# A change to a kernel

A Trainium2 kernel in Tile. Each change is traced through the code before it is run; then its result is given, and at the end why.

## The inputs

From the reference program:

~~~python
D_MODEL = 1024
BATCH = 1
SEQ = 512
DEPTH = 2
DEC_BATCH = 8
DEC_SEQ = 1
PAST_LEN = 1024
PAGE_SIZE = 128
N_A_LAYERS = DEPTH // 2
N_B_LAYERS = DEPTH - N_A_LAYERS
D_PLE = 256
EPS = 1e-6
D_RNN = (5 * D_MODEL) // 4
N_RG_BLOCKS = 16
RG_BLOCK = D_RNN // N_RG_BLOCKS
RG_CONV_W = 4
RG_C = 8.0
D_FF = 3 * D_MODEL
FFN_CONV_W = 3
HEAD_DIM = 64
N_HEADS = D_MODEL // HEAD_DIM
N_KV_HEADS = 2
HPG = N_HEADS // N_KV_HEADS
L_CMP = 32
D_CMP = 16
CMP_HIDDEN = 2 * HEAD_DIM
L_SLC = 64
N_SEL = 16
WINDOW = 512
Q_BLOCK = 128
ROPE_THETA = 10000.0
NEG = -1e30
kernel_name = 'hawk_nsa_yoco_decoder_step'
~~~

The reference program's inputs, by name, type and shape:

~~~text
x_prompt: float32 [1, 512, 1024]
x_sample: float32 [8, 1, 1024]
p_prompt: float32 [2, 1, 512, 256]
p_sample: float32 [2, 8, 1, 256]
cache_cmp_kv: float32 [80, 128, 2, 2, 64]
cache_slc_kv: float32 [80, 128, 2, 2, 64]
cache_win_kv: float32 [8, 512, 2, 2, 64]
state_rg_conv: float32 [1, 8, 3, 1280]
state_rg_h: float32 [1, 8, 1280]
state_ffn_conv: float32 [2, 8, 2, 6144]
page_table: int32 [8, 8]
g_mix: float32 [2, 1024]
g_ffn: float32 [2, 1024]
g_ple: float32 [2, 1024]
g_final: float32 [1024]
rg_w_in: float32 [1, 1024, 2560]
rg_conv_w: float32 [1, 4, 1280]
rg_conv_b: float32 [1, 1280]
rg_w_a: float32 [1, 16, 80, 80]
rg_b_a: float32 [1, 16, 80]
rg_w_x: float32 [1, 16, 80, 80]
rg_b_x: float32 [1, 16, 80]
rg_lambda: float32 [1, 1280]
rg_w_out: float32 [1, 1280, 1024]
g_kv: float32 [1024]
w_kv: float32 [1024, 768]
cmp_pos: float32 [32, 2, 64]
cmp_w1: float32 [2, 2048, 128]
cmp_b1: float32 [2, 128]
cmp_w2: float32 [2, 128, 64]
attn_w_qg: float32 [1, 1024, 1072]
attn_w_o: float32 [1, 1024, 1024]
ffn_w_up: float32 [2, 1024, 6144]
ffn_conv_w: float32 [2, 3, 6144]
ffn_conv_b: float32 [2, 6144]
ffn_w_down: float32 [2, 3072, 1024]
ple_w_in: float32 [2, 256, 1024]
ple_w_gate: float32 [2, 1024, 1024]
~~~

## The kernel

This version passes the check below. Parts that the changes do not touch are left out, as marked.

~~~python
from contextlib import ExitStack
import numpy as np
import concourse.bass as bass
import concourse.tile as tile
from concourse import mybir
from concourse._compat import with_exitstack
F32 = mybir.dt.float32
F32R = mybir.dt.float32r
BF = mybir.dt.bfloat16
I32 = mybir.dt.int32
AF = mybir.ActivationFunctionType
OP = mybir.AluOpType
# ... lines 13 to 15 left out
NP = 512
NS = 8
NT = NP + NS
HN = NT // 2
# ... lines 20 to 58 left out
VECS = (("g_mix", 16), ("g_ffn", 16), ("g_ple", 16), ("g_final", 8), ("g_kv", 8), ("rg_conv_w", 40),
# ... lines 60 to 66 left out
def pack(inputs):
# ... lines 68 to 72 left out
    for m in range(10):
        ks = gate_tiles(m)
        lo, hi = m * 128, m * 128 + 128
        for gi, n in enumerate(("rg_w_a", "rg_w_x")):
            for ki, k in enumerate(ks):
                o = GOFF[m] + (gi * len(ks) + ki) * 128
                for b in range(lo // 80, (hi - 1) // 80 + 1):
                    c0, c1 = max(lo, b * 80), min(hi, b * 80 + 80)
                    p0, p1 = max(k * 128, b * 80), min(k * 128 + 128, b * 80 + 80)
                    if p0 < p1:
                        gates[p0 - k * 128:p1 - k * 128, o + c0 - lo:o + c1 - lo] = \
                            a[n][0, b, p0 - b * 80:p1 - b * 80, c0 - b * 80:c1 - b * 80]
# ... lines 85 to 94 left out
def kernel_body(ctx: ExitStack, tc: tile.TileContext, I, O):
# ... lines 96 to 99 left out
    PP = scope.enter_context(tc.tile_pool(name="ps", bufs=1, space=PSUM))
# ... lines 101 to 107 left out
    def MM():
        return PP.tile([128, 2, 512], F32, name="mm", tag="mm", bufs=pbuf["mm"])
    def TR():
        return PP.tile([128, 512], F32, name="tr", tag="tr", bufs=pbuf["tr"])
# ... lines 112 to 119 left out
    def split(src, hi, lo, hi_eng=None, lo_eng=None):
        if hi_eng is None or hi_eng is act:
            act.activation(hi, src, AF.Copy)
# ... lines 123 to 125 left out
    def splits(*items):
        for src, hi, lo in items:
            act.activation(hi, src, AF.Copy)
# ... lines 129 to 149 left out
    def x_block(tb):
        rows = 128 if tb < 4 else NS
        for q in range(0, 8, 4):
            ps = TR()
# ... lines 154 to 159 left out
    def V(name, i=0):
        c = voff[name] + i
        return vec[:, c:c + 1]
# ... lines 163 to 183 left out
    class Stream:
# ... lines 185 to 189 left out
        def add(self, load, cols, views):
            c = len(self.chunks)
            self.chunks.append((load, cols))
            for q, v in enumerate(views):
                self.units.append((c, v, q == len(views) - 1))
# ... lines 195 to 229 left out
    def add_cols(w, K, c0, n):
        wv = w.rearrange("(k p) n -> p k n", p=128)
        def load(raw):
            sp.dma_start(k3(raw[:, :K * 256], K), wv[:, :, c0 + n * 128:c0 + n * 128 + 256])
        ws.add(load, K * 256, [
            (lambda raw, q=q: (k3(raw[:, :K * 256], K)[:, :, q * 128:(q + 1) * 128], K, 128)) for q in range(2)])
    def add_dense(w, K, c0, N):
        for n in range(0, N, 2):
            add_cols(w, K, c0, n)
# ... lines 239 to 275 left out
    def ffn_order():
        o = []
        for c in range(3):
            for jj in range(8):
                o.append(("up", 8 * c + jj))
                if c and jj == 0:
                    o.append(("down", c - 1))
        o.append(("down", 2))
        return o
    def emit_k(ps, h, l, ki, xh, xl, first, last, m=128):
        seq = ((h, xh), (h, xl), (l, xh))
        for q, (w, xx) in enumerate(seq):
            for hf in range(2):
                pe.matmul(ps[:m, hf, 0:HN], w[:, ki, :m], xx[:, hf * HN:(hf + 1) * HN],
                          start=first and q == 0, stop=last and q == 2)
    def dense(N, K, rhs, post, kouter=1, parts=1, m=128, n0=0, mid=None, at=None):
        n = n0
        while n < N:
            g = min(kouter if n == n0 else 1, N - n)
            us = [[ws.take() for _ in range(parts)] for _ in range(g)]
            pss = [MM() for _ in range(g)]
            kk = K // parts
            for k in range(K):
                for a in range(g):
                    h, l = us[a][k // kk][1]
                    emit_k(pss[a], h, l, k % kk, rhs[k][0], rhs[k][1], k == 0, k == K - 1, m)
                if at is not None and k in at:
                    at[k]()
            if mid is not None:
                mid()
            for a in range(g):
                for u, _ in us[a]:
                    ws.done(u)
                post(n + a, pss[a])
            ws.ahead()
            n += g
    class Norm:
# ... lines 313 to 322 left out
        def rstd(self):
            acc = self.acc[:, :NT]
            ps = TR()
            for c in range(5):
                c0 = c * 128 if c < 4 else NT - 128
                pe.matmul(ps[:, 2 * c:2 * c + 2], acc[:, c0:c0 + 128], onesf, start=True, stop=True)
# ... lines 329 to 344 left out
        def bcast(self, y, c0=120):
            r = T()
            ps = TR()
# ... lines 348 to 350 left out
            ps = TR()
            pe.transpose(ps[:, 0:128], y[:, 4:5].to_broadcast([128, 128]), ident)
            act.copy(r[:, NP:NT], ps[:, c0:c0 + NS])
# ... lines 354 to 356 left out
    def make_xg(xj, g):
        h, l = T(F32R), T(F32R)
        act.activation(h[:, :NT], xj, AF.Copy, scale=g)
# ... lines 360 to 396 left out
    def xg_part(j, c0, c1, eng):
        h, l = (t[:, c0:c1] for t in xg[j])
        act.activation(h, x[:, j, c0:c1], AF.Copy, scale=V("g_mix", j))
        if eng is dve:
            dve.scalar_tensor_tensor(l, x[:, j, c0:c1], V("g_mix", j), f32(h), op0=OP.mult, op1=OP.subtract)
        else:
            tm = T()[:, c0:c1]
            eng.tensor_mul(tm, x[:, j, c0:c1], V("g_mix", j).to_broadcast([128, c1 - c0]))
            eng.tensor_sub(l, tm, f32(h))
    with tc.manual_schedule():
# ... lines 407 to 440 left out
        dense(1, 8, xg, lambda n, ps: xps.append(ps))
        dense(2, 8, xg, lambda n, ps: xps.append(ps), n0=1)
        ws.stop = 3
        dense(3, 8, xg, lambda n, ps: xps.append(ps), n0=2, at={1: lambda: rst.append(nm.bcast(y, 0))})
# ... lines 445 to 478 left out
    def post_xr(m, ps):
        xr, xc = T(), T()
        pool.memset(xr[:, 0:3], 0.0)
        evac_scaled(xr[:, 3:3 + NT], ps, rstd)
        act.activation(xc[:, :NT], xr[:, 3:3 + NT], AF.Identity, scale=V("rg_conv_w", 30 + m), bias=V("rg_conv_b", m))
        pool.tensor_copy(st_c[:, :, m], xr[:, NP:NP + 11])
        xq.append((m, xr, xc))
        if m:
            conv_xr()
    def conv_xr():
        m, xr, xc = xq.pop(0)
        for d in (1, 2, 3):
            dve.scalar_tensor_tensor(xc[:, :NP], xr[:, 3 - d:3 - d + NP], V("rg_conv_w", (3 - d) * 10 + m),
                                     xc[:, :NP], op0=OP.mult, op1=OP.add)
        pool.tensor_add(xc[:, NP:NT], xc[:, NP:NT], pre[:, m, :])
        h, l = T(F32R), T(F32R)
        split(xc[:, :NT], h[:, :NT], l[:, :NT])
# ... lines 496 to 503 left out
    def gates(m):
# ... lines 505 to 507 left out
        pr, pi = MM(), MM()
        for gi, ps in enumerate((pr, pi)):
# ... lines 510 to 513 left out
        act.activation(halves(r[:, :NT]), pr[:, :, 0:HN], AF.Sigmoid, bias=V("rg_b_a", m))
        act.activation(halves(i[:, :NT]), pi[:, :, 0:HN], AF.Sigmoid, bias=V("rg_b_x", m))
        xc = T()
        pool.tensor_add(xc[:, :NT], f32(xcs[m][0][:, :NT]), f32(xcs[m][1][:, :NT]))
        pool.tensor_mul(i[:, :NT], i[:, :NT], xc[:, :NT])
        rr[m], xi[m] = r, i
        ws.ahead()
    def decay(m):
        r = rr[m][:, :NT]
        ae = aa[m] = T()
        act.activation(ae[:, :NT], r, AF.Exp, scale=rgs[:, 1, m:m + 1])
        act.activation(r, r, AF.Tanh, scale=rgs[:, 0, m:m + 1])
# ... lines 526 to 556 left out
    SLOTS = ["e0 e1 r0 e2 r1 e3 r2", "e4 r3 e5 r4 e6 r5", "e7 r6 e8 r7 e9 r8 r9",
             "s0 s1 d0 s2 d1 s3 d2 c0 s4 d3 c1 s5 d4 c2", "s6 d5 c3 s7 d6 c4 s8 s9 d7 c5 g0 g1 g2 g3",
# ... lines 559 to 576 left out
    def state_rows(stash, nr, dst):
        w = nr * 10
        ps = TR()
# ... lines 580 to 593 left out
    def ple_in(t):
        ph, pl = [T(F32R) for _ in range(2)], [T(F32R) for _ in range(2)]
        for a in range(2):
            for col, blocks in ((0, [(t[q // 2][:, (q % 2) * 256 + a * 128:(q % 2) * 256 + (a + 1) * 128], 128)
                                     for q in range(4)]),
                                (NP, [(t[2][:NS, a * 128:(a + 1) * 128], NS)])):
                ps = TR()
# ... lines 601 to 606 left out
    def pin_units(pt):
        res = []
        for g in range(2):
            u, (h, l) = ws.take()
            for n in range(4):
                ps = MM()
# ... lines 613 to 617 left out
                res.append(t)
# ... lines 619 to 622 left out
    def into_x(gname, goff, nm, out):
        def post(n, ps):
            xn = x[:, n, :]
            dve.tensor_add(halves(xn), halves(xn), ps[:, :, 0:HN])
            if nm is not None:
                out.append(make_xg(xn, V(gname, goff + n)))
# ... lines 629 to 641 left out
    def ffn(i, xg, rstd, pv, nm, xgn):
# ... lines 643 to 645 left out
        def half(j, ps):
# ... lines 647 to 650 left out
            act.activation(t[:, :NT], up[:, 2:2 + NT], AF.Identity, scale=V("ffn_conv_w", 144 * i + 96 + j), bias=V("ffn_conv_b", 48 * i + j))
            for d in (1, 2):
                dve.scalar_tensor_tensor(t[:, :NP], up[:, 2 - d:2 - d + NP], V("ffn_conv_w", 144 * i + (2 - d) * 48 + j),
# ... lines 654 to 666 left out
        for kind, v in ffn_order():
# ... lines 668 to 672 left out
            else:
# ... lines 674 to 680 left out
                if last:
                    pins.append(pin_units(ple_in(pl)))
                dense(8, 8, rhs, p, n0=4)
        return st
    def ffn_state_out(i, st):
        for q0, n in ((0, 4), (4, 1)):
            ps = TR()
# ... lines 688 to 701 left out
    def ple(i, xg, rstd, pin, after, n0=0, N=8):
# ... lines 703 to 732 left out
    def after0(n):
        xgk.append(make_xg(x[:, n, :], V("g_kv", n)))
# ... lines 735 to 749 left out
    ps = TR()
# ... lines 751 to 757 left out
    act.activation(poshl[:, :, :, 0], posf, AF.Copy)
# ... lines 759 to 763 left out
    def cmp_bias():
        ps = TR()
# ... lines 766 to 773 left out
    def cmp_bias_t(brow):
        ps = TR()
# ... lines 776 to 778 left out
        for j in range(2):
            dve.scalar_tensor_tensor(bias[:, j, 2:3], bias[:, j, 0:1], V("cmp_b1", j), bias[:, j, 1:2],
# ... lines 781 to 784 left out
    def rope(src):
        ps = MM()
        rot = T()
        for hf in range(2):
            pe.matmul(ps[:, hf, 0:HN], rmat, src[:, hf * HN:(hf + 1) * HN], start=True, stop=True)
# ... lines 790 to 798 left out
    def kv_rows(tb):
        ps, t = TR(), T()
        c0 = tb * 128
        for q in range(4):
            pe.transpose(ps[:, q * 128:(q + 1) * 128], kv[2 + q][:, c0:c0 + 128], ident)
        act.copy(t[:, 0:512], ps)
        for q, name in enumerate(("slc_kv_prompt", "win_kv_prompt")):
            sp.dma_start(O[name][0, c0:c0 + 128].rearrange("t j g d -> t (j g d)"), t[:, q * 256:(q + 1) * 256])
# ... lines 807 to 809 left out
    def kv_rows_sample():
        ps = TR()
# ... lines 812 to 819 left out
    def cmp_rows(tb):
        ps, t = TR(), T()
        c0, rows = (tb * 128, 128) if tb < 4 else (NP, NS)
        for q in range(2):
            pe.transpose(ps[:rows, q * 128:(q + 1) * 128], kv[q][:, c0:c0 + rows], ident)
        dve.tensor_copy(t[:rows, 0:256], ps[:rows, 0:256])
        dst = (O["cmp_kv_prompt"][0, c0:c0 + 128].rearrange("t j g d -> t (j g d)") if tb < 4
# ... lines 827 to 838 left out
    NB = 6
# ... lines 840 to 844 left out
    def s1_rows(gr, j, q):
        raw = raws[gr, q]
        for g in range(2):
            t = T()
            (act.copy if g else dve.tensor_copy)(k3(t[:, 0:512], 8), raw[:, :, j, g * 64:(g + 1) * 64])
            gts.setdefault((gr, j), []).append(t)
# ... lines 851 to 861 left out
    def s1_t(gr, j, i):
        h, l = W(), W()
        hv_, lv_ = (q[:, 0:128 * NB].rearrange("p (t q b) -> p t q b", t=2, b=NB) for q in (h, l))
        for b0, n in ((0, 4), (4, 2)):
# ... lines 866 to 868 left out
            ps = TR()
# ... lines 870 to 876 left out
    def s1_m(gr, j, i):
        if j == 0 and i == 0:
            hps[gr] = MM()
        ps = hps[gr][:, j, 0:NH]
        h, l = fls.pop((gr, j, i))
        for n, (t, off) in enumerate(((0, 0), (0, 1), (1, 0), (1, 1))):
            wh, wl = w1(j, off * 8 + t * 4 + i)
            c0 = t * 64 * NB + off * NB
            xh, xl = h[:, c0:c0 + NH], l[:, c0:c0 + NH]
# ... lines 886 to 895 left out
    def s1_out(gr):
# ... lines 897 to 900 left out
        ps = MM()
# ... lines 902 to 962 left out
    with tc.manual_schedule():
# ... lines 964 to 967 left out
        dense(2, 8, xgk, post_kv, kouter=2,
              at={4: root_k, 5: lambda: w1_split(0, 0, 2), 6: seq(bcast_k, lambda: w1_split(0, 2, 4))})
        scope.close()
        PP = scope.enter_context(tc.tile_pool(name="ps", bufs=1, space=PSUM))
        pbuf = dict(mm=2, tr=4)
        s1_raw(0, 0)
        dense(3, 8, xgk, post_kv, n0=2, at={3: lambda: rope_kv(2), 4: lambda: w1_split(1, 0, 2)})
        dense(4, 8, xgk, post_kv, n0=3, at={3: lambda: rope_kv(4), 4: lambda: w1_split(1, 2, 4)})
# ... lines 976 to 981 left out
        dense(6, 8, xgk, post_kv, n0=5, at={4: lambda: s1_t(*steps[0]), 6: lambda: s1_t(*steps[1])})
# ... lines 983 to 990 left out
        for n in range(len(steps)):
# ... lines 992 to 1000 left out
            elif n == 4:
                kv_rows_sample()
            elif n < 10:
# ... lines 1004 to 1006 left out
            if 15 <= n < 23:
                j = n - 15
                xgm.append(make_xg(x[:, j, :], V("g_mix", 8 + j)))
# ... lines 1010 to 1016 left out
        PP = scope.enter_context(tc.tile_pool(name="ps", bufs=1, space=PSUM))
        pbuf = dict(mm=3, tr=2)
        dense(1, 8, xgm, post_g, m=48, at={4: lambda: s1_out(2)})
# ... lines 1020 to 1029 left out
    def gate_t():
        ps = TR()
# ... lines 1032 to 1044 left out
    def qstack(src, e):
        t = T(F32R)
        a, o = slice(e * 64, (e + 1) * 64), slice((1 - e) * 64, (2 - e) * 64)
        act.activation(t[a, :NP], src[a, :NP], AF.Copy)
# ... lines 1049 to 1051 left out
    def cmp_quad(qd):
        g = qd // 2
        ps = TR()
# ... lines 1055 to 1076 left out
    def cmp_t(qd, pr):
        pt = TR()
# ... lines 1079 to 1088 left out
    def post_q(n, ps):
# ... lines 1090 to 1093 left out
        if n == 6:
            for q in range(6):
                qpt.append(W() if q < 4 else T(F32R))
# ... lines 1097 to 1111 left out
    def kstack(g, br, part=None):
        s = kv[2 + 2 * br][g * 64:(g + 1) * 64, :NP]
        own, oth = (slice(q * 64, (q + 1) * 64) for q in (g, 1 - g))
        if not part:
# ... lines 1116 to 1118 left out
            act.activation(h[own, :NP], s, AF.Copy)
            dve.tensor_sub(l[own, :NP], s, f32(h[own, :NP]))
        h, l = kst[br, g]
        if part != 0:
            act.activation(h[oth, :NP], s, AF.Copy)
# ... lines 1124 to 1134 left out
    def sample_k(b):
# ... lines 1136 to 1139 left out
        pss = []
        for q in range(3):
            ps = TR()
# ... lines 1143 to 1151 left out
        prev.append((kh, kl, wh, wl))
# ... lines 1153 to 1188 left out
    def sample_i():
        ps = TR()
# ... lines 1191 to 1206 left out
    def ptiles(src, n, dg):
        res = []
        for q in range(n // 4):
            ps = TR()
# ... lines 1211 to 1218 left out
    def sample_p(part):
        if part == 0:
            ps = TR()
# ... lines 1222 to 1240 left out
    def sample_v(n, part):
# ... lines 1242 to 1247 left out
        ps = TR()
# ... lines 1249 to 1257 left out
        later.append(out)
# ... lines 1259 to 1263 left out
    def sample_o():
        ps = TR()
# ... lines 1266 to 1279 left out
    def scores(h, i):
# ... lines 1281 to 1283 left out
        if i < 2:
            ps = TR() if h < 2 else SC()
# ... lines 1286 to 1295 left out
        else:
            pss = [SC(), SC()]
            for br in range(2):
                for q in range(2):
                    pe.matmul(pss[br][:, 0:n], l, kst[br, g][q][:, 0:n], start=q == 0, stop=False)
                pe.matmul(pss[br][:, i * 128:n], idb, mdb, start=False, stop=True)
            P_[h, i] = [q[:, 0:n] for q in pss], None
# ... lines 1303 to 1342 left out
    def transp(h, i, br):
        p = P_[h, i][0]
        ps = TP[br] = TR()
# ... lines 1346 to 1352 left out
        ps = TP.pop(br)
# ... lines 1354 to 1403 left out
    def wo_split(q):
# ... lines 1405 to 1408 left out
        wo.append((h, l))
# ... lines 1410 to 1417 left out
    def wo_mm(a, js):
        while len(wps) <= a:
            wps.append([SC() if 2 * len(wps) + hf < 3 else TR() for hf in range(2)])
        for j in js:
            h, l = wo[2 * a + j // 4]
            for q, (w, xx) in enumerate(((h, 0), (h, 1), (l, 0))):
                for hf in range(2):
                    pe.matmul(wps[a][hf][:, 0:HN], w[:, j % 4, :], OT[j][xx][:, hf * HN:(hf + 1) * HN],
                              start=j == 0 and q == 0, stop=j == 7 and q == 2)
    def attend(k):
# ... lines 1428 to 1476 left out
        elif WK <= k < WK + 6:
# ... lines 1478 to 1487 left out
        elif k == VS[-1] + 2:
            sample_o()
    dense(7, 8, xgm, post_q)
    def post_q7(n, ps):
# ... lines 1492 to 1494 left out
        act.activation(qst[7][0][:, :NP], t[:, :NP], AF.Copy)
# ... lines 1496 to 1498 left out
    with tc.manual_schedule():
        scope.close()
        PP = scope.enter_context(tc.tile_pool(name="ps", bufs=1, space=PSUM))
        pbuf = dict(mm=2, tr=3, o=1)
        dense(8, 8, xgm, post_q7, n0=7, at={2: lambda: after_q(6), 4: lambda: sample_k(0)})
# ... lines 1504 to 1511 left out
        PP = scope.enter_context(tc.tile_pool(name="ps", bufs=1, space=PSUM))
# ... lines 1513 to 1515 left out
        ps = cmp_quad(3)
# ... lines 1517 to 1542 left out
                qs_[b - 3] = qstack(qr[0], b - 3)
        qrh = qrl = prev = None
        ps_n = TR()
        mm3(ps_n[:, 0:8], qah[:, 0:128], qal[:, 0:128], knh, knl, True, True)
        qah = qal = None
        qpt.clear()
        maskb = cst[:, CMB:CMB + 8]
        sl, pw = W(F32), T()
        for q in range(2):
            dve.tensor_tensor(sl[:, q * 512:(q + 1) * 512].rearrange("p (r k e) -> p r k e", r=4, e=8),
                              ps_sl[q].rearrange("p (r k e) -> p r k e", k=16, e=8),
                              mk[:, 2, :].unsqueeze(1).unsqueeze(3).to_broadcast([128, 4, 16, 8]), op=OP.add)
        dve.tensor_reduce(col(11), ps_w, AX.X, OP.max, negate=True)
        act.activation(pw[:, 0:512], ps_w, AF.Exp, bias=col(11), accum_out=col(12))
        attend(-1)
        for n in range(3):
            v_load(n)
        dve.tensor_mul(mk[:, 3, 0:8], ps_n[:, 0:8], maskb)
        dve.tensor_reduce(col(5), mk[:, 3, 0:8], AX.X, OP.add)
        dve.tensor_reduce(col(6), sl[:, 0:1024], AX.X, OP.max)
        dve.tensor_tensor(col(6), col(6), col(5), op=OP.max)
        dve.tensor_scalar(col(7), col(6), -1.0, None, op0=OP.mult)
        act.activation(sl[:, 0:1024], sl[:, 0:1024], AF.Exp, bias=col(7), accum_out=col(8))
        act.activation(col(9), col(5), AF.Exp, bias=col(7))
        dve.reciprocal(col(13), col(12))
        dve.tensor_mul(col(13), col(13), g128[:, 2:3])
        dve.tensor_scalar(dgs[:, 128:256], ident, col(13), None, op0=OP.mult)
        attend(0)
        dve.tensor_add(col(8), col(8), col(9))
        dve.reciprocal(col(10), col(8))
        dve.tensor_mul(col(10), col(10), g128[:, 1:2])
        dve.tensor_scalar(dgs[:, 0:128], ident, col(10), None, op0=OP.mult)
        dve.tensor_mul(col(9), col(9), col(10))
        dve.tensor_scalar(pn[:, 0:8], maskb, col(9), None, op0=OP.mult)
        ps_sl = ps_w = ps_c = None
        for u in range(1, NU + 6):
            attend(u)
        nm, xgn = Norm(), []
        for a in range(3):
            wo_mm(a, (7,))
        for a in range(3):
            for hf in range(2):
                xc = x[:, a, hf * HN:(hf + 1) * HN]
                dve.tensor_add(xc, xc, wps[a][hf][:, 0:HN])
        ws.ahead()
        for a in range(3):
            xgn.append(make_xg(x[:, a, :], V("g_ffn", 8 + a)))
            nm.add(x[:, a, :])
        wps.clear()
        wo.clear()
    scope.close()
    PP = scope.enter_context(tc.tile_pool(name="ps", bufs=1, space=PSUM))
    pbuf = dict(mm=3, tr=2)
    pvf = ffn_state(1)
    dense(8, 8, OT, into_x("g_ffn", 8, nm, xgn), n0=3)
    OT = None
    rstd = nm.full()
    nm, xgp = Norm(), []
    st = ffn(1, xgn, rstd, pvf, nm, xgp)
    rstd = nm.full()
    ffn_state_out(1, st)
    nmf = Norm()
    yw, ys, fin = {}, [], {}
    hcols = [(0, 256), (256, NT)]
    def after1(n):
        nmf.add(x[:, n, :])
        fin[n] = T()
        act.activation(fin[n][:, :NT], x[:, n, :], AF.Copy, scale=V("g_final", n))
        if n:
            final_t(n - 1)
    def final_t(n, halves_=(0, 1)):
        if not yw:
            for h in range(2):
                for q in range(2):
                    yw[h, q] = W(F32)
            ys.extend([T(), T()])
        t = fin[n]
        q, a = n // 4, slice((n % 4) * 128, (n % 4 + 1) * 128)
        ps = TR()
        for h in halves_:
# ... lines 1623 to 1629 stand in the diff
        if 1 in halves_:
# ... lines 1631 to 1637 stand in the diff
        for k in range(8):
            for q, (w, xx) in enumerate(((h, xgp[k][0]), (h, xgp[k][1]), (l, xgp[k][0]))):
                pe.matmul(ps[:, hf, 0:c1 - c0], w[:, k, :], xx[:, c0:c1], start=k == 0 and q == 0, stop=k == 7 and q == 2)
            if at is not None and k in at:
                at[k]()
    def last_post(n, ps, hf):
        c0, c1 = hcols[hf]
        if n not in zq:
            zq[n], sqs[n], fin[n] = T(), T(), T()
        z, xc = zq[n][:, c0:c1], x[:, n, c0:c1]
        dve.tensor_mul(z, ps[:, hf, 0:c1 - c0], rstd[:, c0:c1])
        act.activation(z, z, AF.Sigmoid)
# ... lines 1650 to 1661 stand in the diff
                      start=n == 6 and q == 0, stop=n == 7 and q == 1 + hf)
    def last_root(hf):
        return nmf.root(k3(ones_ps[hf][:, 0:4 + 2 * hf], 2 + hf)[:, :, 0])
    def last_out(y, hf):
        for q in range(2):
            for t in range(2):
                v = k3(yw[hf, q], 2)[:, t, :]
                if t:
                    act.activation(v, v, AF.Copy, scale=y[:, t:t + 1])
                else:
                    dve.tensor_scalar(v, v, y[:, t:t + 1], None, op0=OP.mult)
            sp.dma_start(O["y_prompt"][0, hf * 256:(hf + 1) * 256, q * 512:(q + 1) * 512].rearrange("(t p) c -> p t c", p=128),
                         k3(yw[hf, q], 2))
    with tc.manual_schedule():
        us = [ws.take() for _ in range(2)]
        pss = [MM() for _ in range(2)]
        ple_tail(5, after1)
        last_mm(us[0], pss[0], 0)
        last_post(6, pss[0], 0)
        last_mm(us[1], pss[1], 0, at={1: lambda: final_t(5)})
# ... lines 1682 to 1693 stand in the diff
        for q in range(2):
            t = ys[q][:, 0:512]
            dve.tensor_scalar(t, t, y[:, 2:3], None, op0=OP.mult)
            sp.dma_start(O["y_sample"].rearrange("b t d -> (b t) d")[:, q * 512:(q + 1) * 512], t[120:128, :])
_INS = ['x_prompt', 'x_sample', 'p_prompt', 'p_sample', 'cache_cmp_kv', 'cache_slc_kv', 'cache_win_kv',
        'state_rg_conv', 'state_rg_h', 'state_ffn_conv', 'page_table', 'g_mix', 'g_ffn', 'g_ple', 'g_final',
        'rg_w_in', 'rg_conv_w', 'rg_conv_b', 'rg_w_a', 'rg_b_a', 'rg_w_x', 'rg_b_x', 'rg_lambda', 'rg_w_out',
        'g_kv', 'w_kv', 'cmp_pos', 'cmp_w1', 'cmp_b1', 'cmp_w2', 'attn_w_qg', 'attn_w_o',
        'ffn_w_up', 'ffn_conv_w', 'ffn_conv_b', 'ffn_w_down', 'ple_w_in', 'ple_w_gate']
_PACKED = [n for n, _ in VECS] + ["rg_w_a", "rg_w_x", "state_rg_h"]
_OUTS = [('y_prompt', (1, 512, 1024)), ('y_sample', (8, 1, 1024)),
         ('cmp_kv_prompt', (1, 512, 2, 2, 64)), ('cmp_kv_sample', (8, 1, 2, 2, 64)),
         ('slc_kv_prompt', (1, 512, 2, 2, 64)), ('slc_kv_sample', (8, 1, 2, 2, 64)),
         ('win_kv_prompt', (1, 512, 2, 2, 64)), ('win_kv_sample', (8, 512, 2, 2, 64)),
         ('rg_conv_prompt', (1, 1, 3, 1280)), ('rg_conv_sample', (1, 8, 3, 1280)),
         ('rg_h_prompt', (1, 1, 1280)), ('rg_h_sample', (1, 8, 1280)),
         ('ffn_conv_prompt', (2, 1, 2, 6144)), ('ffn_conv_sample', (2, 8, 2, 6144))]
def kernel(**inputs):
    import concourse.bacc as bacc
    from concourse.bass_utils import run_bass_kernel_spmd
    nc = bacc.Bacc("TRN2", target_bir_lowering=False, num_devices=1)
    arrays = pack(inputs)
    I = {n: nc.dram_tensor("in_" + n, a.shape, mybir.dt.from_np(a.dtype), kind="ExternalInput").ap()
         for n, a in arrays.items()}
    O = {n: nc.dram_tensor("out_" + n, s, F32, kind="ExternalOutput").ap() for n, s in _OUTS}
    with tile.TileContext(nc) as tc:
        kernel_body(tc, I, O)
    r = run_bass_kernel_spmd(nc, [{"in_" + n: a for n, a in arrays.items()}], core_ids=[0])
    return tuple(r.results[0]["out_" + n] for n, _ in _OUTS)
~~~

## The check

Each version is built for the chip and then run in the instruction-level simulator with its race detector on. The run must end, and the outputs must be finite and agree with the reference within bounds. A version can fail by a data race, a semaphore race, a deadlock, NaN or inf, wrong values, a read of memory that it has not written, or a refusal by the build. The simulator fills memory that was never written with NaN and refuses most reads of bytes that still belong to an earlier tile. Tile gives a tile its slot at its first write; tiles of one tag take their slots in the order in which the code first writes them, while other ready work may be reordered; a deadlock over slots is found when the kernel is built.

## Change 1, to the kernel above

~~~diff
--- before.py
+++ after.py
@@ -1623,7 +1623,7 @@
             for tb in (2 * h, 2 * h + 1):
                 pe.transpose(ps[:, tb * 128:(tb + 1) * 128], t[:, tb * 128:(tb + 1) * 128], ident)
         if 1 in halves_:
-            ps2 = TR()
+            ps2 = ps if len(halves_) == 1 else TR()
             pe.transpose(ps2[:, 0:128], t[:, NT - 128:NT], ident)
         for h in halves_:
             (act.copy if n % 2 else dve.tensor_copy)(k3(yw[h, q], 2)[:, :, a], k3(ps[:, h * 256:(h + 1) * 256], 2))
@@ -1631,7 +1631,7 @@
             (dve.tensor_copy if n % 2 else act.copy)(ys[q][:, a], ps2[:, 0:128])
     pin1 = pins.pop()
     ple(1, xgp, rstd, pin1, after1, 0, 6)
-    zq, sqs, ones_ps = {}, {}, {}
+    zq, sqs, ones_ps, ones_mm = {}, {}, {}, []
     def last_mm(u, ps, hf, at=None):
         c0, c1 = hcols[hf]
         h, l = u[1]
@@ -1650,12 +1650,16 @@
         dve.tensor_mul(z, z, pin1[n][:, c0:c1])
         dve.tensor_add(xc, xc, z)
         act.activation(sqs[n][:, c0:c1], xc, AF.Square)
-        act.activation(fin[n][:, c0:c1], xc, AF.Copy, scale=V("g_final", n))
         if n == 6:
             dve.tensor_add(sqs[6][:, c0:c1], sqs[6][:, c0:c1], nmf.acc[:, c0:c1])
+        elif hf:
+            last_ones(7, 1)
+        act.activation(fin[n][:, c0:c1], xc, AF.Copy, scale=V("g_final", n))
     def last_ones(n, hf):
         if n == 6:
-            ones_ps[hf] = TR()
+            if hf == 0:
+                ones_mm.append(MM())
+            ones_ps[hf] = ones_mm[0][:, hf, 0:10]
         for q, c in enumerate((0, 1) if hf == 0 else (2, 3, 4)):
             c0 = c * 128 if c < 4 else NT - 128
             pe.matmul(ones_ps[hf][:, 2 * q:2 * q + 2], sqs[n][:, c0:c0 + 128], onesf,
@@ -1682,12 +1686,10 @@
         last_post(7, pss[1], 0)
         last_mm(us[0], pss[0], 1, at={2: lambda: last_ones(6, 0), 4: lambda: final_t(6, (0,))})
         last_post(6, pss[0], 1)
-        last_mm(us[1], pss[1], 1, at={2: lambda: last_ones(7, 0), 4: lambda: final_t(7, (0,))})
+        last_mm(us[1], pss[1], 1, at={1: lambda: last_ones(7, 0), 2: lambda: last_out(last_root(0), 0),
+                                      3: lambda: final_t(7, (0,)), 5: lambda: last_ones(6, 1),
+                                      7: lambda: final_t(6, (1,))})
         last_post(7, pss[1], 1)
-        last_out(last_root(0), 0)
-        last_ones(6, 1)
-        final_t(6, (1,))
-        last_ones(7, 1)
         y = last_root(1)
         final_t(7, (1,))
         last_out(y, 1)
~~~

### Trace

1. The diff, hunk by hunk:
   - `final_t`: `ps2 = ps if len(halves_) == 1 else TR()`. The sample transpose shares the `tr` bank in single-half calls, columns 0:128.
   - Setup: a new list `ones_mm`.
   - `last_post`: the `fin` activation moves below the `n == 6` branch, and a new `elif hf: last_ones(7, 1)` precedes it.
   - `last_ones`: the sums move from two `TR()` tiles to one `MM()` tile, `ones_mm[0][:, hf, 0:10]`.
   - Tail schedule: `last_mm(us[1], pss[1], 1, ...)` now runs callbacks at k=1 `last_ones(7, 0)`, k=2 `last_out(last_root(0), 0)`, k=3 `final_t(7, (0,))`, k=5 `last_ones(6, 1)`, k=7 `final_t(6, (1,))`. The four calls that followed `last_post(7, pss[1], 1)` are gone.

2. Shared bank in `final_t`. Does the sample transpose overwrite a prompt block? With `halves_ == (1,)`, the loop covers tb 2 and 3, so columns 256:384 and 384:512 of `ps`. `ps2[:, 0:128]` is columns 0:128. With `halves_ == (0,)` the branch is skipped. With `(0, 1)` the length is 2 and a fresh `TR()` is taken as before. The three single-half transposes do not accumulate, so clearing of written-bits between them is harmless. The readers `ps[:, 256:512]` and `ps2[:, 0:128]` see distinct columns. ScalarE and VectorE read the same bank, and Tile serialises engine pairs on one bank of one tensor. This place closes.

3. Where the sums now live. `MM()` is `[128, 2, 512]` F32: 4096 bytes per partition, two banks of 2 KiB. With `pbuf = dict(mm=3, tr=2)` the pool is 3*2 + 2 = 8 banks, unchanged. Is there a slot? `pss` holds two of three; the third is first written in `last_ones(6, 0)`, at k=2 of `last_mm(us[0], pss[0], 1)`. The body of `ple_tail` is left out, but `ple_tail(5, after1)` is called before that point, so the n=5 work that could hold the third slot precedes it. No printed line waits on a later release.

4. Accumulation flags. For hf=0 the matmuls write columns 0:2 and 2:4 of bank 0; start is true only for n=6, q=0, and the Trainium skill's PSUM page states that such a matmul clears the bits of its whole bank, so q=1 overwrites. Then n=7, q=0,1 add, with stop at q=1. For hf=1 columns 0:2, 2:4, 4:6 of bank 1, stop at q=2. The two groups lie in separate banks, so `last_ones(6, 1)` at k=5 cannot clear hf=0's bits. `ones_ps[hf]` is now an access pattern of 10 columns; slices `[:, 0:4]` and `[:, 0:6]` stay inside it. The operands of `matmul` keep their kind.

5. Producers of the squares. `last_ones(7, 0)` at k=1 reads `sqs[7][:, 0:256]`, written in `last_post(7, pss[1], 0)` two calls earlier. `last_ones(6, 1)` at k=5 reads columns 256:384, 384:512, 392:520 of `sqs[6]`, written in `last_post(6, pss[0], 1)`, the `nmf.acc` add included. The new `last_ones(7, 1)` in `last_post` follows the Square of `sqs[7][:, 256:520]`. Does it also fire for n=6? No: it is in the `elif` of `n == 6`, and only for hf=1. So hf=0's sum is complete after k=1, and `last_root(0)` at k=2 has finished data.

6. The moved `fin` write. `final_t(6, (1,))` at k=7 reads `fin[6][:, 256:520]`, written in `last_post(6, pss[0], 1)` already. `final_t(7, (0,))` at k=3 reads `fin[7][:, 0:256]`, from `last_post(7, pss[1], 0)`. `final_t(7, (1,))` follows `last_post(7, pss[1], 1)`. These close.

7. `last_out(last_root(0), 0)` at k=2: who writes `yw[0, q]` first? `final_t` writes `k3(yw[h, q], 2)[:, :, a]` with `q = n // 4` and `a` the 128 columns at `(n % 4) * 128`.
   - `yw[0, 0]`: n=0..3, columns 0:128 through 384:512, all done through `after1` by n=4.
   - `yw[0, 1]`: n=4 gives 0:128; n=5 gives 128:256 through `final_t(5)`; n=6 gives 256:384 through `final_t(6, (0,))` at k=4 of the previous `last_mm`; n=7 gives 384:512 through `final_t(7, (0,))`.
   The only call that supplies half 0 of n=7 is the one at k=3 of the same `last_mm`.

8. Which callback comes first? `for k in range(8)` ends each trip with `if at is not None and k in at: at[k]()`. So k=2 emits `last_out` and k=3 emits `final_t(7, (0,))`. In `last_out`, `v = k3(yw[hf, q], 2)[:, t, :]` is the full 512 columns. For q=1 and t=0 the instruction `dve.tensor_scalar(v, v, ...)` reads columns 384:512 of `yw[0, 1]`, which no emitted instruction has written; t=1 does the same with `act.activation(v, v, AF.Copy, ...)`. The following DMA then sends that region to `y_prompt`.

9. Could something reorder this to safety? Tile derives dependencies from the traced access order; a write traced after a read is made to wait for it, never the reverse. `yw[0, 1]` is allocated as `W(F32)` once in `if not yw:`, and no memset of it is printed. In the old order `final_t(7, (0,))` ran as a callback and `last_out(last_root(0), 0)` after the whole loop, so the block existed. Here it does not, on any schedule. The 128 columns for both t hold either never-written bytes or those of an earlier `W` tile. Even past that point, output columns 896:1024 of rows 0:256 would lack the n=7 values.

10. Remaining place: `last_out(y, 1)` comes after `final_t(7, (1,))`, with n=6 half 1 done at k=7, so half 1 is complete.

11. Weighing: slots, banks, accumulation and square producers hold up. The certain fault is the read in `last_out` at k=2 of columns 384:512 of `yw[0, 1]`, ahead of their only write at k=3. The forecast is a refused read of unwritten or stale tile bytes, met before any output comparison.

Verdict before the run: it reads memory that it has not written, or goes out of bounds (chance of passing: 3 in 100).

### Result

The version read memory that it had not written, or went out of bounds.

~~~text
RuntimeError: Attempt to read data for sbuf tensor w_19302 (id: 1919) accessed memory that's potentially conflicting with
  - w_19239 (line 105, id: 1913)
~~~

## Trying a fix

Step 8 of the trace found this fault. The refused read is of w_19302 (id 1919), likely `yw[0, 1]`; w_19239 (id 1913) is the earlier tile whose bytes still stand there. The repair must emit `final_t(7, (0,))` before `last_out(last_root(0), 0)`; exchanging their callbacks does it.

~~~diff
--- before.py
+++ after.py
@@ -1687,6 +1687,6 @@
         last_mm(us[0], pss[0], 1, at={2: lambda: last_ones(6, 0), 4: lambda: final_t(6, (0,))})
         last_post(6, pss[0], 1)
-        last_mm(us[1], pss[1], 1, at={1: lambda: last_ones(7, 0), 2: lambda: last_out(last_root(0), 0),
-                                      3: lambda: final_t(7, (0,)), 5: lambda: last_ones(6, 1),
+        last_mm(us[1], pss[1], 1, at={1: lambda: last_ones(7, 0), 2: lambda: final_t(7, (0,)),
+                                      3: lambda: last_out(last_root(0), 0), 5: lambda: last_ones(6, 1),
                                       7: lambda: final_t(6, (1,))})
         last_post(7, pss[1], 1)
~~~

At k=2 `final_t(7, (0,))` writes the last 128 columns of `yw[0, 1]`, and `last_out` scales the full tile at k=3. The sums for half 0 are complete at k=1, and half 1 uses another bank and other `yw` tiles. Slot counts stay the same. The remaining risk is a fault hidden by the first, in the left-out body of `root`; it looks small. Chance of passing: 90 in 100.

The patched version passed the check.

The run confirms that the patched version passes; it was not run on a chip. The patch cures the fault: the columns for n=7 are written at k=2, before `last_out` scales and stores them at k=3. They are columns 384:512 of each of the tile's two parts of 512 columns, and not only the last 128 columns of the tile. Since `final_t(7, (0,))` fills no other `yw` tile, the pass also bears out that the refused read was of `yw[0, 1]`. It gives up only that `last_out` stands one callback later, still inside the same `last_mm`. The other hunks passed together with it, and no run tested one of them alone. No other printed place needs the same mend.

## Why change 1 failed

A slot's bytes belong to the earlier tile until the new tile writes them, and Tile does not move a write traced later ahead of a read of the same bytes. The first half of the rule comes from the check, the second from the order in which Tile traces accesses. Before the change, `last_out(last_root(0), 0)` stood after the whole loop that held `final_t(7, (0,))`.

The output would be wrong on a chip too (not run): by the code, the DMA sends scaled stale bytes to `y_prompt`, and the later write cannot mend them.

The trace in hindsight. The forecast was right, by the real cause. Step 8 decided it, on step 7's list of who fills `yw[0, 1]`.

One slip: step 5 puts the write of `sqs[7]` "two calls earlier"; `last_post(7, pss[1], 0)` stands three calls before that `last_mm`, with two between. Its conclusion holds.

Step 3 rested partly on the left-out `ple_tail`. The patched version keeps the `MM()` sums, the shared `ps2` bank and the moved `fin` write, so the doubts of steps 2, 3, 4 and 6 are settled for the simulator. The trace named no second fault, and the run showed none.

To carry over. When a store or in-place scaling is moved earlier into a loop's callbacks, list every call that fills the bytes it reads, and check that each is emitted before it: at a lower callback index, earlier in the same callback, or in an earlier call.
